# A change to a kernel

A Trainium2 kernel in Tile for eight cores. Each change is traced through the code before it is run; then its result is given, and at the end why.

## The inputs

From the reference program:

~~~python
D_MODEL = 1024
BATCH = 1
SEQ = 2048
DEPTH = 1
D_MIX = D_MODEL
HEAD_DIM = 64
W_A = D_MIX // 4
W_B = D_MIX // 4
W_C = D_MIX - W_A - W_B
N_HEADS_A = W_A // HEAD_DIM
N_Q_HEADS = W_C // HEAD_DIM
GQA_GROUP = 4
N_KV_HEADS = N_Q_HEADS // GQA_GROUP
KV_W = N_KV_HEADS * HEAD_DIM
CHUNK = 128
CONV_WIDTH = 31
CONV_PAD = CONV_WIDTH // 2
WINDOW = 128
BLOCK = 128
N_BUCKETS = 32
MAX_DISTANCE = 128
LN_EPS = 1e-5
NEG_INF = -1e30
DEEPNORM_ALPHA = (2 * DEPTH) ** 0.25
DEEPNORM_BETA = (8 * DEPTH) ** -0.25
SPLITS = (W_A, W_A, W_A,
          W_B, W_B, W_B,
          W_C, KV_W, KV_W, W_C)
D_IN = 3 * W_A + 3 * W_B + 2 * W_C + 2 * KV_W
kernel_name = 'hybrid_gmlp_conformer_swa_deepnorm'
_drawn_inputs = setup_float32
def setup_float32(seed: int = 0) -> dict:
    key = jax.random.key(0)
    ks = jax.random.split(key, 20)
    f32 = jnp.float32
    nrm = lambda k, shape: jax.random.normal(k, shape, f32)
    return {
        'x': nrm(ks[0], (BATCH, SEQ, D_MODEL)),
        'ln_in_g': 1.0 + 0.05 * nrm(ks[1], (D_MODEL,)),
        'ln_in_b': 0.02 * nrm(ks[2], (D_MODEL,)),
        'w_in': nrm(ks[3], (DEPTH, D_MODEL, D_IN)) * D_MODEL ** -0.5,
        'gmlp_ln_g': 1.0 + 0.05 * nrm(ks[4], (DEPTH, W_A)),
        'gmlp_ln_b': 0.02 * nrm(ks[5], (DEPTH, W_A)),
        'w_spatial': nrm(ks[6], (DEPTH, N_HEADS_A, CHUNK, CHUNK)) * CHUNK ** -0.5,
        'b_spatial': 1.0 + 0.1 * nrm(ks[7], (DEPTH, N_HEADS_A, CHUNK)),
        'conv_w': nrm(ks[8], (DEPTH, CONV_WIDTH, W_B)) * CONV_WIDTH ** -0.5,
        'conv_b': 0.02 * nrm(ks[9], (DEPTH, W_B)),
        'conv_ln_g': 1.0 + 0.05 * nrm(ks[10], (DEPTH, W_B)),
        'conv_ln_b': 0.02 * nrm(ks[11], (DEPTH, W_B)),
        'attn_sink': 0.5 * nrm(ks[12], (DEPTH, N_Q_HEADS)),
        'rel_bias': 0.5 * nrm(ks[13], (N_BUCKETS, N_Q_HEADS)),
        'w_out': nrm(ks[14], (DEPTH, D_MIX, D_MODEL)) * (D_MIX ** -0.5) * DEEPNORM_BETA,
        'post_ln_g': 1.0 + 0.05 * nrm(ks[15], (DEPTH, D_MODEL)),
        'post_ln_b': 0.02 * nrm(ks[16], (DEPTH, D_MODEL)),
    }
def setup_float32(seed=0):
    import zlib
    import numpy as np
    out = dict(_drawn_inputs(seed))
    spreads = {}
    factors = {'gmlp_ln_g': 8.0,
     'gmlp_ln_b': 45.328,
     'b_spatial': 5.95,
     'conv_b': 8.0,
     'conv_ln_g': 8.0,
     'conv_ln_b': 43.067,
     'attn_sink': 64.0,
     'rel_bias': 5.396,
     'post_ln_b': 2.861}
    for name, (base, spread) in spreads.items():
        noise = np.random.default_rng([zlib.crc32(name.encode()), seed]).standard_normal(out[name].shape)
        drawn = base * np.exp(spread * noise) if base else spread * noise
        out[name] = __import__('jax').numpy.asarray(drawn.astype(out[name].dtype))
    for name, factor in factors.items():
        out[name] = (out[name] * factor).astype(out[name].dtype)
    return out
def setup_inputs():
    return {k: jnp.asarray(v).astype(jnp.bfloat16) for k, v in setup_float32(0).items()}
~~~

## The kernel

This version passes the check below. Lines that stand in the diff are not repeated here, as marked.

~~~python
import math
import ml_dtypes
import numpy as np
import concourse.bass as bass
from concourse import mybir
from concourse.libnrt import PhysicalAddress, get_dma_mask_from_physical, logical_to_physical_core_id
F32 = mybir.dt.float32
# ... lines 8 to 19 stand in the diff
        b = n
    else:
        v = np.float32(np.log(np.float32(n) / np.float32(8.0))) / np.float32(math.log(128 / 8)) * np.float32(8)
        b = min(8 + int(v), 15)
    return b + (16 if rel > 0 else 0)
def kernel(tc, ins, outs):
    nc = tc.nc
    out = outs[0]
    x = ins["x"][0]
    w_in = ins["w_in"][0]
# ... lines 30 to 36 stand in the diff
    c_bf = nc.inline_tensor(c_np.astype(bf), name="cmat")
    oh = np.zeros((32, 512), np.float32)
    ml = np.zeros((8, 512), np.float32)
    for j in range(511):
        rel = j - 255
        if abs(rel) <= 128:
            oh[_bucket(rel), j] = 1.0
        else:
# ... lines 45 to 118 stand in the diff
        nc.sync.dma_start(out=wo[64:128, 4:8, :], in_=w_out[768:1024].rearrange("(k p) n -> p k n", p=64))
# ... lines 120 to 392 stand in the diff
~~~

## The check

Each version is built for the chip and then run in the instruction-level simulator with its race detector on. The run must end, and the outputs must be finite and agree with the reference within bounds. A version can fail by a data race, a semaphore race, a deadlock, NaN or inf, wrong values, a read of memory that it has not written, or a refusal by the build. The simulator fills memory that was never written with NaN and refuses most reads of bytes that still belong to an earlier tile. Tile gives a tile its slot at its first write; tiles of one tag take their slots in the order in which the code first writes them, while other ready work may be reordered; a deadlock over slots is found when the kernel is built.

## Change 1, to the kernel above

~~~diff
--- before.py
+++ after.py
@@ -8,12 +8,13 @@
 BF = mybir.dt.bfloat16
 ACT = mybir.ActivationFunctionType
 OP = mybir.AluOpType
-AX = mybir.AxisListType
 NEG = -1e30
 EPS = 1e-5
 ALPHA = 2.0 ** 0.25
+SP = mybir.EngineType.SP
+POOL = mybir.EngineType.Pool
 def input_shard_spec():
-    return {}
+    return {"x": (None, ("core_a", "core_b", "hbm"), None)}
 def _bucket(rel):
     n = abs(rel)
     if n < 8:
@@ -30,7 +31,7 @@
     w_out = ins["w_out"][0]
     bf = ml_dtypes.bfloat16
     ident_np = np.eye(128, dtype=np.float32)
-    c_np = np.zeros((128, 384), np.float32)
+    c_np = np.zeros((128, 288), np.float32)
     c_np[:, 0:128] = ident_np
     c_np[:, 128:256] = ident_np[:, ::-1]
     c_np[:, 256:288] = np.tile(np.eye(32, dtype=np.float32), (4, 1))
@@ -45,74 +46,168 @@
             ml[:, j] = NEG
     ml[:, 511] = NEG
     oh_d = nc.inline_tensor(oh.astype(bf), name="onehot")
-    ml_d = nc.inline_tensor(ml.astype(np.float32), name="maskline")
-    fl = np.zeros((8, 128, 4), np.float32)
-    fl[0, :, 0] = NEG
-    fl[7, :, 1] = NEG
-    fl[:, :, 2:4] = 1.0
-    fl[0, :, 2] = 0.0
-    fl[7, :, 3] = 0.0
-    fl_d = nc.inline_tensor(fl, name="flags")
+    ml_d = nc.inline_tensor(ml.astype(bf), name="maskline")
     with (
         tc.sbuf_pool(name="sb", bufs=1) as sb,
         tc.sbuf_pool(name="wk", bufs=2) as wk,
         tc.psum_pool(name="ps", bufs=1) as ps,
-        tc.dram_pool(name="dr", bufs=1) if False else tc.tile_pool(name="dr", bufs=1, space=bass.MemoryType.DRAM) as dr,
+        tc.tile_pool(name="dr", bufs=1, space=bass.MemoryType.DRAM) as dr,
+        tc.manual_schedule(engines={SP}),
     ):
         def ptile(tag, bufs, shape, dt=F32):
             return ps.tile(shape, dt, name=tag, tag=tag, bufs=bufs)
         def pA(shape, dt=F32):
-            return ptile("pA", 4, shape, dt)
-        pid = nc.sync.partition_id()
-        xs = sb.tile([128, 4, 1024], BF, name="xs")
-        xv = x.rearrange("(n p) d -> n p d", p=128)
-        tl = [(pid * 2 + 15) % 16, pid * 2, pid * 2 + 1, (pid * 2 + 2) % 16]
-        for i in (1, 2, 0, 3):
-            nc.sync.dma_start(out=xs[:, i, :], in_=xv[bass.ds(tl[i], 1)].rearrange("o p d -> p (o d)"))
-        cm = sb.tile([128, 384], BF, name="cm")
-        nc.scalar.dma_start(out=cm[:], in_=c_bf[:, :])
-        ident = cm[:, 0:128]
-        jrev = cm[:, 128:256]
-        eye32 = cm[:, 256:288]
+            return ptile("pA", 3, shape, dt)
+        mm = nc.tensor.matmul
+        xs = sb.tile([128, 2, 1024], BF, name="xs")
+        for i in range(2):
+            nc.sync.dma_start(out=xs[:, i, :], in_=x[i * 128:(i + 1) * 128, :])
+        cm = sb.tile([128, 288], BF, name="cm")
+        oht = sb.tile([32, 512], BF, name="oht")
+        mlt = sb.tile([8, 512], BF, name="mlt")
+        rb = sb.tile([32, 8], BF, name="rb")
         vrow = sb.tile([32, 128], BF, name="vrow")
         nc.vector.memset(vrow[:], 0.0)
+        nc.scalar.dma_start(out=oht[:], in_=oh_d[:, :])
+        nc.scalar.dma_start(out=rb[:], in_=ins["rel_bias"][:, :])
+        nc.scalar.dma_start(out=mlt[:], in_=ml_d[:, :])
+        nc.scalar.dma_start(out=cm[:], in_=c_bf[:, :])
         nc.scalar.dma_start(out=vrow[0:8, :], in_=ins["ln_in_g"].rearrange("(k p) -> k p", p=128))
         nc.scalar.dma_start(out=vrow[8:16, :], in_=ins["ln_in_b"].rearrange("(k p) -> k p", p=128))
         nc.scalar.dma_start(out=vrow[16:18, :], in_=ins["conv_b"][0].rearrange("(k p) -> k p", p=128))
         nc.scalar.dma_start(out=vrow[18:20, :], in_=ins["conv_ln_g"][0].rearrange("(k p) -> k p", p=128))
         nc.scalar.dma_start(out=vrow[20:22, :], in_=ins["conv_ln_b"][0].rearrange("(k p) -> k p", p=128))
-        nc.scalar.dma_start(out=vrow[22:26, :], in_=ins["b_spatial"][0])
+        ident = cm[:, 0:128]
+        jrev = cm[:, 128:256]
+        eye32 = cm[:, 256:288]
         wt = sb.tile([128, 8, 2816], BF, name="wt")
         wv = w_in.rearrange("(k p) n -> p k n", p=128)
         def wload(a, b):
             nc.sync.dma_start(out=wt[:, :, a:b], in_=wv[:, :, a:b])
+        wload(2048, 2304)
+        zt0 = sb.tile([128, 1], F32, name="zt0")
+        nc.vector.memset(zt0[:], 0.0)
+        gl0 = sb.tile([128, 1], BF, name="gl0")
+        nc.scalar.activation(gl0[:], zt0[:], ACT.Gelu_apprx_tanh)
+        mhalf = sb.tile([128, 2], F32, name="mhalf")
+        nc.gpsimd.memset(mhalf[:], -0.5)
+        ones = sb.tile([128, 128], BF, name="ones")
+        nc.gpsimd.memset(ones[:], 1.0 / 256.0)
+        one1 = sb.tile([128, 128], BF, name="one1")
+        nc.gpsimd.memset(one1[:], 1.0)
+        wl = sb.tile([8, 8, 4, 32], BF, name="wl")
+        nc.gpsimd.memset(wl[:].rearrange("u g s c -> u (g s c)").bitcast(F32), 0.0)
+        kvy = sb.tile([128, 4, 288], BF, name="kvy")
+        for b in (0, 3):
+            nc.gpsimd.memset(kvy[:, b, :], 0.0)
+            nc.gpsimd.memset(kvy[:, b, 287:288], NEG)
+        nc.gpsimd.memset(kvy[:, 1:3, 286:288], 0.0)
+        pl = pA([8, 512])
+        mm(pl[:], lhsT=rb[:], rhs=oht[:], start=True, stop=True)
+        lin = sb.tile([8, 512], BF, name="lin")
+        nc.vector.tensor_tensor(lin[:], pl[:], mlt[:], op=OP.add)
+        lind = dr.tile([8, 512], BF, name="lind")
+        nc.sync.dma_start(out=lind[:], in_=lin[:])
+        wload(768, 1280)
         wload(0, 512)
-        oht = sb.tile([32, 512], BF, name="oht")
-        nc.scalar.dma_start(out=oht[:], in_=oh_d[:, :])
-        mlt = sb.tile([8, 512], F32, name="mlt")
-        nc.scalar.dma_start(out=mlt[:], in_=ml_d[:, :])
-        rb = sb.tile([32, 8], BF, name="rb")
-        nc.scalar.dma_start(out=rb[:], in_=ins["rel_bias"][:, :])
-        flg = sb.tile([128, 4], F32, name="flg")
-        nc.sync.dma_start(out=flg[:], in_=fl_d[bass.ds(pid, 1)].rearrange("o p f -> p (o f)"))
-        wload(1536, 2304)
+        bt = sb.tile([128, 8, 640], BF, name="bt")
+        la = lind[:]
+        nc.sync.dma_start(out=bt[:, :, 128:512], in_=bass.AP(la.tensor, la.offset, [[1, 128], [512, 8], [1, 384]]))
         sink = sb.tile([128, 8], BF, name="sink")
-        nc.scalar.dma_start(out=sink[:], in_=ins["attn_sink"][0].partition_broadcast(128))
+        nc.sync.dma_start(out=sink[:], in_=ins["attn_sink"][0].partition_broadcast(128))
+        wload(1536, 2048)
+        bsr = sb.tile([1, 4, 128], BF, name="bsr")
+        nc.sync.dma_start(out=bsr[:], in_=ins["b_spatial"][:, :, :])
         wsr = sb.tile([128, 4, 128], BF, name="wsr")
-        nc.scalar.dma_start(out=wsr[:], in_=ins["w_spatial"][0].rearrange("h i j -> i h j"))
+        nc.sync.dma_start(out=wsr[:], in_=ins["w_spatial"][0].rearrange("h i j -> i h j"))
         gAb = sb.tile([128, 2, 256], BF, name="gAb")
-        nc.scalar.dma_start(out=gAb[:, 0, :], in_=ins["gmlp_ln_g"][0].partition_broadcast(128))
-        nc.scalar.dma_start(out=gAb[:, 1, :], in_=ins["gmlp_ln_b"][0].partition_broadcast(128))
-        wl = sb.tile([8, 8, 4, 32], BF, name="wl")
-        nc.vector.memset(wl[:], 0.0)
+        nc.sync.dma_start(out=gAb[:, 0, :], in_=ins["gmlp_ln_g"][0].partition_broadcast(128))
+        nc.sync.dma_start(out=gAb[:, 1, :], in_=ins["gmlp_ln_b"][0].partition_broadcast(128))
         cw = ins["conv_w"][0]
         for s in range(4):
             nu = 8 if s < 3 else 7
-            nc.scalar.dma_start(out=wl[0:nu, :, s, :], in_=cw[s::4].rearrange("u (g c) -> u g c", c=32))
-        wload(768, 1280)
+            nc.sync.dma_start(out=wl[0:nu, :, s, :], in_=cw[s::4].rearrange("u (g c) -> u g c", c=32))
         wload(2304, 2816)
+        xh = sb.tile([128, 2, 1024], BF, name="xh")
+        xT = sb.tile([128, 8, 256], BF, name="xT")
+        def rstd_of(var_ap, n, tag, eps=EPS):
+            v = wk.tile([128, n], F32, name=tag + "v")
+            nc.vector.tensor_scalar(v[:], var_ap, eps, None, op0=OP.add)
+            r = wk.tile([128, n], F32, name=tag + "r")
+            nc.gpsimd.tensor_tensor(r[:], v[:], mhalf[:, 0:n], op=OP.pow)
+            return r
+        pv = pA([128, 32], BF)
+        nc.tensor.transpose(pv[:], vrow[:], ident[0:32, 0:32])
+        fv = sb.tile([128, 32], F32, name="fv")
+        nc.vector.tensor_copy(fv[:], pv[:])
+        for i in range(2):
+            st = wk.tile([128, 2, 6], F32, name="st")
+            for h in range(2):
+                nc.vector.bn_stats(st[:, h, :], xs[:, i, h * 512:(h + 1) * 512])
+            mv = wk.tile([128, 2], F32, name="mv")
+            nc.vector.bn_aggr(mv[:], st[:])
+            r = rstd_of(mv[:, 1:2], 1, "ln")
+            nc.vector.tensor_scalar(xh[:, i, :], xs[:, i, :], mv[:, 0:1], r[:, 0:1], op0=OP.subtract, op1=OP.mult)
+            pt = pA([128, 8, 128], BF)
+            for k in range(8):
+                nc.tensor.transpose(pt[:, k, :], xh[:, i, k * 128:(k + 1) * 128], ident)
+            for k in range(8):
+                o = xT[:, k, i * 128:(i + 1) * 128]
+                if k in (1, 4, 6):
+                    nc.scalar.activation(o, pt[:, k, :], ACT.Identity, bias=fv[:, 8 + k:9 + k], scale=fv[:, k:k + 1])
+                else:
+                    nc.vector.tensor_scalar(o, pt[:, k, :], fv[:, k:k + 1], fv[:, 8 + k:9 + k], op0=OP.mult, op1=OP.add)
+        pvv = pA([128, 2, 128])
+        for i in range(2):
+            for k in range(8):
+                mm(pvv[:, i, :], lhsT=xT[:, k, i * 128:(i + 1) * 128], rhs=wt[:, k, 2176:2304], start=(k == 0), stop=(k == 7))
+        nc.scalar.copy(kvy[:, 1:3, 128:256], pvv[:])
+        pk = pA([128, 2, 128])
+        for k in range(8):
+            mm(pk[:].rearrange("p a b -> p (a b)"), lhsT=wt[:, k, 2048:2176], rhs=xT[:, k, :], start=(k == 0), stop=(k == 7))
+        nc.vector.tensor_copy(kvy[:, 1:3, 0:128], pk[:])
+        def fproj(w0):
+            p = pA([128, 2, 256])
+            for ct in range(2):
+                for k in range(8):
+                    mm(p[:, ct, :], lhsT=wt[:, k, w0 + ct * 128:w0 + ct * 128 + 128], rhs=xT[:, k, :], start=(k == 0), stop=(k == 7))
+            return p
+        y = sb.tile([128, 2, 288], BF, name="y")
+        nc.vector.memset(y[:, :, 286:288], 0.0)
+        pb = fproj(1024)
+        pa = fproj(768)
+        thb = wk.tile([128, 2, 256], BF, name="tha")
+        nc.scalar.activation(thb[:], pb[:], ACT.Tanh, scale=0.5)
+        nc.vector.scalar_tensor_tensor(y[:, :, 15:271], thb[:], 1.0, pa[:], op0=OP.add, op1=OP.mult)
+        nc.gpsimd.tensor_copy(kvy[:, 1, 256:286].rearrange("p (a b) -> p a b", a=2), y[:, :, 15:30])
+        nc.gpsimd.tensor_copy(kvy[:, 2, 256:286].rearrange("p (a b) -> p a b", a=2), y[:, :, 256:271])
+        halo = [kvy[:, 0, :], kvy[:, 3, :]]
+        with tc.collective(replica_groups=[list(range(8))], shared_outs=halo, sems=1, alternate_barrier_sems=True) as cc:
+            for arm in tc.SwitchCoreId([POOL]):
+                rk = arm.logical % 8
+                base = arm.logical - rk
+                ph = [logical_to_physical_core_id(base + q, arm.node_id_4, trn_type="TRN2") for q in range(8)]
+                inc = 0
+                for nb, dst, src in ((rk - 1, 0, 1), (rk + 1, 3, 2)):
+                    if 0 <= nb < 8:
+                        pa_ = PhysicalAddress.from_phys(ph[nb], node_id=arm.node_id_4)
+                        cc.remote_dma(kvy[:, dst, :], kvy[:, src, :], remote_sem=cc.sems[0], pid=pa_.pnc, routing_id=pa_.rid,
+                                      dma_engine_mask=get_dma_mask_from_physical(arm.pa.phys, ph[nb]))
+                        inc += bin(get_dma_mask_from_physical(ph[nb], ph[rk])).count("1")
+                cc.wait_inc(cc.sems[0], inc, acquire=halo)
+        nc.gpsimd.tensor_copy(y[:, :, 0:15], kvy[:, 3, 256:286].rearrange("p (a b) -> p a b", a=2))
+        nc.gpsimd.tensor_copy(y[:, :, 271:286], kvy[:, 0, 256:286].rearrange("p (a b) -> p a b", a=2))
+        flg = sb.tile([128, 2], F32, name="flg")
+        nc.gpsimd.tensor_copy(flg[:, 0:1], kvy[:, 0, 287:288])
+        nc.gpsimd.tensor_copy(flg[:, 1:2], kvy[:, 3, 287:288])
+        yd = dr.tile([256, 288], BF, name="yd")
+        nc.sync.dma_start(out=yd[:].rearrange("(t p) n -> p t n", p=128), in_=y[:])
         wload(512, 768)
         wload(1280, 1536)
+        y4 = sb.tile([128, 8, 284], BF, name="y4")
+        ya_ = yd[:]
+        for s in range(4):
+            nc.sync.dma_start(out=y4[32 * s:32 * s + 32], in_=bass.AP(ya_.tensor, ya_.offset + s, [[288, 32], [288 * 32, 8], [1, 284]]))
         wo = sb.tile([128, 8, 1024], BF, name="wo")
         nc.sync.dma_start(out=wo[:, 0:4, :], in_=w_out[0:512].rearrange("(k p) n -> p k n", p=128))
         nc.sync.dma_start(out=wo[0:64, 4:8, :], in_=w_out[512:768].rearrange("(k p) n -> p k n", p=64))
@@ -120,273 +215,218 @@
         gpb = sb.tile([128, 2, 1024], BF, name="gpb")
         nc.sync.dma_start(out=gpb[:, 0, :], in_=ins["post_ln_g"][0].partition_broadcast(128))
         nc.sync.dma_start(out=gpb[:, 1, :], in_=ins["post_ln_b"][0].partition_broadcast(128))
-        mhalf = sb.tile([128, 256], F32, name="mhalf")
-        nc.gpsimd.memset(mhalf[:], -0.5)
-        ones = sb.tile([128, 128], BF, name="ones")
-        nc.gpsimd.memset(ones[:], 1.0 / 256.0)
-        ots = []
-        for c in range(2):
-            t = sb.tile([128, 8, 1024], BF, name=f"ot{c}")
-            nc.gpsimd.memset(t[:].rearrange("p r d -> p (r d)").bitcast(F32), 0.0)
-            ots.append(t)
-        xh = sb.tile([128, 4, 1024], BF, name="xh")
-        xT = sb.tile([128, 8, 512], BF, name="xT")
-        def rstd_of(var_ap, shape, tag, eps=EPS):
-            v = wk.tile(shape, F32, name=tag + "v")
-            nc.vector.tensor_scalar(v[:], var_ap, eps, None, op0=OP.add)
-            r = wk.tile(shape, F32, name=tag + "r")
-            nc.gpsimd.tensor_tensor(r[:], v[:], mhalf[:, 0:shape[1]], op=OP.pow)
-            return r
-        def ln_tile(i):
-            st = wk.tile([128, 2, 6], F32, name="st")
-            for h in range(2):
-                nc.vector.bn_stats(st[:, h, :], xs[:, i, h * 512:(h + 1) * 512])
-            mv = wk.tile([128, 2], F32, name="mv")
-            nc.vector.bn_aggr(mv[:], st[:])
-            r = rstd_of(mv[:, 1:2], [128, 1], "ln")
-            nc.vector.tensor_scalar(xh[:, i, :], xs[:, i, :], mv[:, 0:1], r[:, 0:1], op0=OP.subtract, op1=OP.mult)
-        pv = pA([128, 32], BF)
-        nc.tensor.transpose(pv[:], vrow[:], ident[0:32, 0:32])
-        fv = sb.tile([128, 32], F32, name="fv")
-        nc.vector.tensor_copy(fv[:], pv[:])
-        def xpose(tiles, dst):
-            for k0 in (0, 4):
-                pt = pA([128, 4, 256], BF)
-                for k in range(4):
-                    for j, i in enumerate(tiles):
-                        nc.tensor.transpose(pt[:, k, j * 128:(j + 1) * 128], xh[:, i, (k0 + k) * 128:(k0 + k + 1) * 128], ident)
-                for k in range(4):
-                    kk = k0 + k
-                    o = dst(kk)
-                    i_ = pt[:, k, :]
-                    if len(o.shape) == 3:
-                        i_ = i_.rearrange("p (a b) -> p a b", a=2)
-                    if k % 2 == 0:
-                        nc.vector.tensor_scalar(o, i_, fv[:, kk:kk + 1], fv[:, 8 + kk:9 + kk], op0=OP.mult, op1=OP.add)
-                    else:
-                        nc.scalar.activation(o, i_, ACT.Identity, bias=fv[:, 8 + kk:9 + kk], scale=fv[:, kk:kk + 1])
-        ln_tile(1)
-        ln_tile(2)
-        xpose([1, 2], lambda k: xT[:, k, 128:384])
-        ln_tile(0)
-        ln_tile(3)
-        xpose([0, 3], lambda k: xT[:, k, :].rearrange("p (a b) -> p a b", a=4)[:, 0:4:3, :])
-        ug = sb.tile([128, 2, 512], BF, name="ug")
-        for c in range(2):
-            pu = pA([128, 512])
-            for k in range(8):
-                nc.tensor.matmul(pu[:], lhsT=xT[:, k, 128 + c * 128:256 + c * 128], rhs=wt[:, k, 0:512], start=(k == 0), stop=(k == 7))
-            nc.scalar.activation(ug[:, c, :], pu[:], ACT.Gelu_apprx_tanh)
-        pl = pA([8, 512])
-        nc.tensor.matmul(pl[:], lhsT=rb[:], rhs=oht[:], start=True, stop=True)
-        lin = sb.tile([8, 512], BF, name="lin")
-        nc.vector.tensor_tensor(lin[:], pl[:], mlt[:], op=OP.add)
-        lind = dr.tile([8, 512], BF, name="lind")
-        nc.sync.dma_start(out=lind[:], in_=lin[:])
-        bt = sb.tile([128, 2, 8, 384], BF, name="bt")
-        la = lind[:]
-        for c in range(2):
-            nc.sync.dma_start(out=bt[:, c, :, :], in_=bass.AP(la.tensor, la.offset, [[1, 128], [512, 8], [1, 384]]))
-        nc.gpsimd.tensor_scalar(bt[:, 0, :, 0:128], bt[:, 0, :, 0:128], flg[:, 0:1], None, op0=OP.add)
-        nc.gpsimd.tensor_scalar(bt[:, 1, :, 256:384], bt[:, 1, :, 256:384], flg[:, 1:2], None, op0=OP.add)
-        nsink = sb.tile([128, 8], F32, name="nsink")
-        nc.vector.tensor_scalar(nsink[:], sink[:], -1.0, None, op0=OP.mult)
-        kT = sb.tile([128, 512], BF, name="kT")
-        pk = pA([128, 512])
-        for k in range(8):
-            nc.tensor.matmul(pk[:], lhsT=wt[:, k, 2048:2176], rhs=xT[:, k, :], start=(k == 0), stop=(k == 7))
-        nc.vector.tensor_copy(kT[:], pk[:])
+        pu = fproj(0)
+        ug = sb.tile([128, 2, 256], BF, name="ug")
+        nc.scalar.activation(ug[:], pu[:], ACT.Gelu_apprx_tanh)
+        pav = pA([128, 2, 256])
+        av = sb.tile([128, 2, 256], BF, name="av")
+        for c in range(2):
+            for k in range(8):
+                mm(pav[:, c, :], lhsT=xT[:, k, c * 128:(c + 1) * 128], rhs=wt[:, k, 256:512], start=(k == 0), stop=(k == 7))
+        nc.scalar.activation(av[:], pav[:], ACT.Gelu_apprx_tanh)
         qT = sb.tile([128, 4, 2, 128], BF, name="qT")
         for t in range(4):
             pq = pA([128, 2, 128])
             for k in range(8):
                 for g in range(2):
                     w0 = 1536 + 256 * g + 64 * t
-                    nc.tensor.matmul(pq[64 * g:64 * g + 64].rearrange("p a b -> p (a b)"), lhsT=wt[:, k, w0:w0 + 64], rhs=xT[:, k, 128:384],
-                                     start=(k == 0), stop=(k == 7), tile_position=(0, 64 * g), skip_group_check=True)
+                    mm(pq[64 * g:64 * g + 64].rearrange("p a b -> p (a b)"), lhsT=wt[:, k, w0:w0 + 64], rhs=xT[:, k, :],
+                       start=(k == 0), stop=(k == 7), tile_position=(0, 64 * g), skip_group_check=True)
             nc.scalar.activation(qT[:, t, :, ::-1], pq[:], ACT.Copy, scale=0.125)
-        v_sb = sb.tile([128, 4, 128], BF, name="v_sb")
-        pvv = pA([128, 4, 128])
-        for i in range(4):
-            for k in range(8):
-                nc.tensor.matmul(pvv[:, i, :], lhsT=xT[:, k, i * 128:(i + 1) * 128], rhs=wt[:, k, 2176:2304], start=(k == 0), stop=(k == 7))
-        nc.vector.tensor_copy(v_sb[:], pvv[:])
-        y = sb.tile([128, 2, 288], BF, name="y")
-        nc.vector.memset(y[:, :, 286:288], 0.0)
+        nsink = sb.tile([128, 8], F32, name="nsink")
+        nc.vector.tensor_scalar(nsink[:], sink[:], -1.0, None, op0=OP.mult)
+        sh = []
+        for h in range(8):
+            t = sb.tile([128, 385], F32, name=f"sh{h}")
+            nc.gpsimd.tensor_copy(t[:, 384:385], nsink[:, h:h + 1])
+            sh.append(t)
+        nc.vector.tensor_scalar(bt[:, :, 512:640], bt[:, :, 128:256], flg[:, 1:2], None, op0=OP.add)
+        nc.vector.tensor_scalar(bt[:, :, 0:128], bt[:, :, 384:512], flg[:, 0:1], None, op0=OP.add)
+        yT = sb.tile([128, 8, 256], BF, name="yT")
+        cgs = sb.tile([128, 4, 256], BF, name="cgs")
+        def cgate(t):
+            pg = pA([128, 256])
+            for k in range(8):
+                for g in range(2):
+                    w0 = 2304 + 256 * g + 64 * t
+                    mm(pg[64 * g:64 * g + 64, :], lhsT=wt[:, k, w0:w0 + 64], rhs=xT[:, k, :],
+                       start=(k == 0), stop=(k == 7), tile_position=(0, 64 * g), skip_group_check=True)
+            th = wk.tile([128, 256], BF, name="thg")
+            nc.scalar.activation(th[:], pg[:], ACT.Tanh, scale=0.5)
+            nc.vector.scalar_tensor_tensor(cgs[:, t, :], th[:], 1.0, pg[:], op0=OP.add, op1=OP.mult)
+        def attn(c, t):
+            w0 = 1 if c == 0 else 0
+            b0 = 256 if c == 0 else 0
+            nm = wk.tile([128, 2], F32, name="nm", bufs=4)
+            rs = wk.tile([128, 2], F32, name="rs", bufs=4)
+            p_sb = wk.tile([128, 2, 385], BF, name="p_sb", bufs=3)
+            for g in range(2):
+                h = t + 4 * g
+                pss = ptile("pS", 2, [128, 3, 128])
+                mm(pss[:], lhsT=qT[64 * g:64 * g + 64, t, c, :], rhs=kvy[64 * g:64 * g + 64, w0:w0 + 3, 0:128], start=True, stop=True)
+                nc.vector.tensor_tensor_reduce(sh[h][:, 0:384], pss[:].rearrange("p a b -> p (a b)"), bt[:, h, b0:b0 + 384], -1.0, nsink[:, h:h + 1], OP.add, OP.min, nm[:, g:g + 1])
+                nc.scalar.activation(p_sb[:, g, :], sh[h][:], ACT.Exp, bias=nm[:, g:g + 1], scale=-1.0, accum_out=rs[:, g:g + 1])
+            rc = wk.tile([128, 2], F32, name="rc", bufs=4)
+            nc.vector.reciprocal(rc[:], rs[:])
+            pTs = wk.tile([128, 2, 3, 128], BF, name="pTs", bufs=2)
+            for g in range(2):
+                dg = wk.tile([128, 128], BF, name="dg", bufs=4)
+                nc.vector.tensor_scalar(dg[:], jrev, rc[:, g:g + 1], None, op0=OP.mult)
+                pT = ptile("pT", 2, [128, 3, 128])
+                for kb in range(3):
+                    mm(pT[:, kb, :], lhsT=p_sb[:, g, kb * 128:(kb + 1) * 128], rhs=dg[:], start=True, stop=True)
+                if g == 0:
+                    nc.vector.tensor_copy(pTs[:, g], pT[:])
+                else:
+                    nc.scalar.copy(pTs[:, g], pT[:])
+            po = ptile("pO", 1, [128, 128])
+            for kb in range(3):
+                for g in range(2):
+                    mm(po[64 * g:64 * g + 64, :], lhsT=kvy[:, w0 + kb, 128 + 64 * g:192 + 64 * g], rhs=pTs[:, g, kb, :],
+                       start=(kb == 0), stop=(kb == 2), tile_position=(0, 64 * g), skip_group_check=True)
+            if c == 0:
+                cgate(t)
+            nc.vector.scalar_tensor_tensor(yT[:, 4 + t, c * 128:(c + 1) * 128], po[:], 0.5 / ALPHA, cgs[:, t, c * 128:(c + 1) * 128], op0=OP.mult, op1=OP.mult)
+        ots = []
+        for c in range(2):
+            t = sb.tile([128, 8, 1024], BF, name=f"ot{c}")
+            for q in range(8):
+                nc.gpsimd.memset(t[:, q, :].bitcast(F32), 0.0)
+            ots.append(t)
+        for t in range(4):
+            attn(0, t)
+        agT = sb.tile([128, 2, 256], BF, name="agT")
+        def gate(w0, dst):
+            pg = fproj(w0)
+            th = wk.tile([128, 2, 256], BF, name="tha")
+            nc.scalar.activation(th[:], pg[:], ACT.Tanh, scale=0.5)
+            nc.vector.scalar_tensor_tensor(dst[:], th[:], 1.0, pg[:], op0=OP.add, op1=OP.mult)
+        gate(512, agT)
+        gu = sb.tile([128, 2, 256], BF, name="gu")
+        nc.gpsimd.tensor_tensor(gu[:], ug[:], agT[:], op=OP.mult)
+        pws = pA([128, 4, 128], BF)
+        for h in range(4):
+            nc.tensor.transpose(pws[:, h, :], wsr[:, h, :], ident)
+        wsT = sb.tile([128, 4, 128], BF, name="wsT")
+        nc.scalar.copy(wsT[:], pws[:])
+        mvA = sb.tile([128, 2, 2], F32, name="mvA")
+        for c in range(2):
+            st = wk.tile([128, 6], F32, name="stv")
+            nc.vector.bn_stats(st[:], av[:, c, :])
+            nc.vector.bn_aggr(mvA[:, c, :], st[:])
+        rA = rstd_of(mvA[:, :, 1], 2, "lv")
+        vg = sb.tile([128, 2, 256], BF, name="vg")
+        for c in range(2):
+            nc.vector.tensor_scalar(vg[:, c, :], av[:, c, :], mvA[:, c, 0:1], rA[:, c:c + 1], op0=OP.subtract, op1=OP.mult)
+        nc.gpsimd.tensor_tensor(vg[:], vg[:], gAb[:, 0:1, :].to_broadcast([128, 2, 256]), op=OP.mult)
+        nc.gpsimd.tensor_tensor(vg[:], vg[:], gAb[:, 1:2, :].to_broadcast([128, 2, 256]), op=OP.add)
+        psp = pA([128, 2, 256])
         for ct in range(2):
-            pa = pA([128, 512])
-            pb = pA([128, 512])
-            for k in range(8):
-                nc.tensor.matmul(pb[:, 0:286], lhsT=wt[:, k, 1024 + ct * 128:1152 + ct * 128], rhs=xT[:, k, 113:399], start=(k == 0), stop=(k == 7))
-            for k in range(8):
-                nc.tensor.matmul(pa[:, 0:286], lhsT=wt[:, k, 768 + ct * 128:896 + ct * 128], rhs=xT[:, k, 113:399], start=(k == 0), stop=(k == 7))
-            th = wk.tile([128, 286], BF, name="thb")
-            nc.scalar.activation(th[:], pb[:, 0:286], ACT.Tanh, scale=0.5)
-            nc.vector.scalar_tensor_tensor(y[:, ct, 0:286], th[:], 1.0, pa[:, 0:286], op0=OP.add, op1=OP.mult)
-        nc.vector.tensor_scalar(y[:, :, 0:15], y[:, :, 0:15], flg[:, 2:3], None, op0=OP.mult)
-        nc.vector.tensor_scalar(y[:, :, 271:286], y[:, :, 271:286], flg[:, 3:4], None, op0=OP.mult)
-        yd = dr.tile([256, 288], BF, name="yd")
-        nc.sync.dma_start(out=yd[:].rearrange("(t p) n -> p t n", p=128), in_=y[:])
-        y4 = sb.tile([128, 8, 284], BF, name="y4")
-        ya_ = yd[:]
-        for s in range(4):
-            nc.sync.dma_start(out=y4[32 * s:32 * s + 32], in_=bass.AP(ya_.tensor, ya_.offset + s, [[288, 32], [288 * 32, 8], [1, 284]]))
+            for c in range(2):
+                for hf in range(2):
+                    h = 2 * ct + hf
+                    o = psp[64 * hf:64 * hf + 64, ct, c * 128:(c + 1) * 128]
+                    mm(o, lhsT=vg[:, c, h * 64:(h + 1) * 64], rhs=wsT[:, h, :], start=True, stop=False, tile_position=(0, 64 * hf), skip_group_check=True)
+                    mm(o, lhsT=one1[0:1, 0:64], rhs=bsr[0:1, h, :], start=False, stop=True, tile_position=(0, 64 * hf), skip_group_check=True)
+        nc.vector.scalar_tensor_tensor(yT[:, 0:2, :], psp[:], 0.5 / ALPHA, gu[:], op0=OP.mult, op1=OP.mult)
+        bgT = sb.tile([128, 2, 256], BF, name="bgT")
+        gate(1280, bgT)
         pw = pA([128, 8, 8], BF)
         for g in range(8):
             nc.tensor.transpose(pw[:, g, :], wl[:, g].rearrange("u s c -> u (s c)"), ident[0:8, 0:8])
         wcol = sb.tile([128, 64], BF, name="wcol")
         nc.vector.tensor_scalar(wcol[:], pw[:].rearrange("p g u -> p (g u)"), 0.5, None, op0=OP.mult)
         w4 = sb.tile([128, 64, 32], BF, name="w4")
-        nc.gpsimd.tensor_tensor(w4[:], wcol[:].unsqueeze(2).to_broadcast([128, 64, 32]), eye32.unsqueeze(1).to_broadcast([128, 64, 32]), op=OP.mult)
-        yT = sb.tile([128, 8, 256], BF, name="yT")
-        cgs = sb.tile([128, 4, 256], BF, name="cgs")
-        for t in range(4):
-            pg = pA([128, 256])
-            for k in range(8):
-                for g in range(2):
-                    w0 = 2304 + 256 * g + 64 * t
-                    nc.tensor.matmul(pg[64 * g:64 * g + 64, :], lhsT=wt[:, k, w0:w0 + 64], rhs=xT[:, k, 128:384],
-                                     start=(k == 0), stop=(k == 7), tile_position=(0, 64 * g), skip_group_check=True)
-            th = wk.tile([128, 256], BF, name="thg")
-            nc.scalar.activation(th[:], pg[:], ACT.Tanh, scale=0.5)
-            nc.vector.scalar_tensor_tensor(cgs[:, t, :], th[:], 1.0, pg[:], op0=OP.add, op1=OP.mult)
-        agb = sb.tile([128, 2, 256], BF, name="agb")
-        pg = pA([128, 2, 256])
-        for c in range(2):
-            for k in range(8):
-                nc.tensor.matmul(pg[:, c, :], lhsT=xT[:, k, 128 + c * 128:256 + c * 128], rhs=wt[:, k, 512:768], start=(k == 0), stop=(k == 7))
-        th = wk.tile([128, 2, 256], BF, name="tha")
-        nc.scalar.activation(th[:], pg[:], ACT.Tanh, scale=0.5)
-        nc.vector.scalar_tensor_tensor(agb[:], th[:], 1.0, pg[:], op0=OP.add, op1=OP.mult)
-        bgs = sb.tile([128, 2, 256], BF, name="bgs")
-        pg = pA([128, 2, 256])
-        for ct in range(2):
-            for k in range(8):
-                nc.tensor.matmul(pg[:, ct, :], lhsT=wt[:, k, 1280 + ct * 128:1408 + ct * 128], rhs=xT[:, k, 128:384], start=(k == 0), stop=(k == 7))
-        th = wk.tile([128, 2, 256], BF, name="tha")
-        nc.scalar.activation(th[:], pg[:], ACT.Tanh, scale=0.5)
-        nc.vector.scalar_tensor_tensor(bgs[:], th[:], 1.0, pg[:], op0=OP.add, op1=OP.mult)
-        pws = pA([128, 4, 128], BF)
-        for h in range(4):
-            nc.tensor.transpose(pws[:, h, :], wsr[:, h, :], ident)
-        wsT = sb.tile([128, 4, 128], BF, name="wsT")
-        nc.scalar.copy(wsT[:], pws[:])
-        for c in range(2):
-            st = wk.tile([128, 6], F32, name="stv")
-            nc.vector.bn_stats(st[:], ug[:, c, 256:512])
-            mv = wk.tile([128, 2], F32, name="mvv")
-            nc.vector.bn_aggr(mv[:], st[:])
-            r = rstd_of(mv[:, 1:2], [128, 1], "lv")
-            vh = wk.tile([128, 256], BF, name="vh")
-            nc.vector.tensor_scalar(vh[:], ug[:, c, 256:512], mv[:, 0:1], r[:, 0:1], op0=OP.subtract, op1=OP.mult)
-            vg = wk.tile([128, 256], BF, name="vg")
-            nc.gpsimd.tensor_tensor(vg[:], vh[:], gAb[:, 0, :], op=OP.mult)
-            nc.gpsimd.tensor_tensor(vg[:], vg[:], gAb[:, 1, :], op=OP.add)
-            psp = pA([128, 4, 64])
-            for h in range(4):
-                nc.tensor.matmul(psp[:, h, :], lhsT=wsT[:, h, :], rhs=vg[:, h * 64:(h + 1) * 64], start=True, stop=True)
-            t1 = wk.tile([128, 4, 64], BF, name="t1")
-            nc.vector.tensor_tensor(t1[:], psp[:], fv[:, 22:26].unsqueeze(2).to_broadcast([128, 4, 64]), op=OP.add)
-            gu = wk.tile([128, 256], BF, name="gu")
-            nc.gpsimd.tensor_tensor(gu[:], ug[:, c, 0:256], agb[:, c, :], op=OP.mult)
-            ya = wk.tile([128, 256], BF, name="ya")
-            nc.vector.tensor_tensor(ya[:], t1[:].rearrange("p h d -> p (h d)"), gu[:], op=OP.mult)
-            pya = pA([128, 2, 128], BF)
-            for j in range(2):
-                nc.tensor.transpose(pya[:, j, :], ya[:, j * 128:(j + 1) * 128], ident)
-            nc.vector.tensor_scalar(yT[:, 0:2, c * 128:(c + 1) * 128], pya[:], 0.5 / ALPHA, None, op0=OP.mult)
+        for q in range(4):
+            qs = slice(q * 16, q * 16 + 16)
+            nc.gpsimd.tensor_tensor(w4[:, qs, :], wcol[:, qs].unsqueeze(2).to_broadcast([128, 16, 32]), eye32.unsqueeze(1).to_broadcast([128, 16, 32]), op=OP.mult)
         pc = pA([128, 2, 256])
         for ct in range(2):
             for u in range(8):
                 for i in range(4):
                     g = ct * 4 + i
-                    nc.tensor.matmul(pc[32 * i:32 * i + 32, ct, :], lhsT=w4[:, g * 8 + u, :], rhs=y4[:, g, 4 * u:4 * u + 256],
-                                     start=(u == 0), stop=(u == 7), tile_position=(0, 32 * i), skip_group_check=True)
+                    mm(pc[32 * i:32 * i + 32, ct, :], lhsT=w4[:, g * 8 + u, :], rhs=y4[:, g, 4 * u:4 * u + 256],
+                       start=(u == 0), stop=(u == 7), tile_position=(0, 32 * i), skip_group_check=True)
         cv = sb.tile([128, 2, 256], BF, name="cv")
         for ct in range(2):
             nc.scalar.activation(cv[:, ct, :], pc[:, ct, :], ACT.Identity, bias=fv[:, 16 + ct:17 + ct])
         pm = pA([128, 256])
         for ct in range(2):
-            nc.tensor.matmul(pm[:], lhsT=ones[:], rhs=cv[:, ct, :], start=(ct == 0), stop=(ct == 1))
+            mm(pm[:], lhsT=ones[:], rhs=cv[:, ct, :], start=(ct == 0), stop=(ct == 1))
         cc_ = sb.tile([128, 2, 256], BF, name="cc_")
         nc.vector.tensor_tensor(cc_[:], cv[:], pm[:].unsqueeze(1).to_broadcast([128, 2, 256]), op=OP.subtract)
         sq = sb.tile([128, 2, 256], BF, name="sq")
         nc.scalar.activation(sq[:], cc_[:], ACT.Square)
-        pvr = pA([128, 256])
-        for ct in range(2):
-            nc.tensor.matmul(pvr[:], lhsT=ones[:], rhs=sq[:, ct, :], start=(ct == 0), stop=(ct == 1))
-        r = rstd_of(pvr[:], [128, 256], "cvr")
+        pvr = pA([128, 2])
+        for c in range(2):
+            for ct in range(2):
+                mm(pvr[:, c:c + 1], lhsT=sq[:, ct, c * 128:(c + 1) * 128], rhs=ones[:, 0:1], start=(ct == 0), stop=(ct == 1))
+        rB = rstd_of(pvr[:], 2, "cvr")
+        dB = sb.tile([128, 2, 128], BF, name="dB")
+        for c in range(2):
+            nc.vector.tensor_scalar(dB[:, c, :], ident, rB[:, c:c + 1], None, op0=OP.mult)
+        prb = pA([128, 256])
+        mm(prb[:], lhsT=one1[:], rhs=dB[:].rearrange("p a b -> p (a b)"), start=True, stop=True)
         cn = sb.tile([128, 2, 256], BF, name="cn")
-        nc.vector.tensor_tensor(cn[:], cc_[:], r[:].unsqueeze(1).to_broadcast([128, 2, 256]), op=OP.mult)
+        nc.vector.tensor_tensor(cn[:], cc_[:], prb[:].unsqueeze(1).to_broadcast([128, 2, 256]), op=OP.mult)
+        gbB = sb.tile([128, 4], F32, name="gbB")
+        nc.vector.tensor_scalar(gbB[:], fv[:, 18:22], 0.25 / ALPHA, None, op0=OP.mult)
         zb = sb.tile([128, 2, 256], BF, name="zb")
         for ct in range(2):
-            nc.vector.tensor_scalar(zb[:, ct, :], cn[:, ct, :], fv[:, 18 + ct:19 + ct], fv[:, 20 + ct:21 + ct], op0=OP.mult, op1=OP.add)
+            nc.vector.tensor_scalar(zb[:, ct, :], cn[:, ct, :], gbB[:, ct:ct + 1], gbB[:, 2 + ct:3 + ct], op0=OP.mult, op1=OP.add)
         th = wk.tile([128, 2, 256], BF, name="tha")
-        nc.scalar.activation(th[:], zb[:], ACT.Tanh, scale=0.5)
+        nc.scalar.activation(th[:], zb[:], ACT.Tanh, scale=2.0 * ALPHA)
         sz = sb.tile([128, 2, 256], BF, name="sz")
         nc.vector.scalar_tensor_tensor(sz[:], th[:], 1.0, zb[:], op0=OP.add, op1=OP.mult)
-        nc.vector.scalar_tensor_tensor(yT[:, 2:4, :], sz[:], 0.25 / ALPHA, bgs[:], op0=OP.mult, op1=OP.mult)
-        with tc.collective(replica_groups=[list(range(8))], shared_outs=[t[:] for t in ots], sems=2) as cc:
-            for c in range(2):
-                for t in range(4):
-                    sms = []
-                    nm = wk.tile([128, 2], F32, name="nm", bufs=4)
-                    rs = wk.tile([128, 2], F32, name="rs", bufs=4)
-                    p_sb = wk.tile([128, 2, 385], BF, name="p_sb", bufs=2)
-                    for g in range(2):
-                        h = t + 4 * g
-                        pss = ptile("pS", 2, [128, 384])
-                        nc.tensor.matmul(pss[:], lhsT=qT[64 * g:64 * g + 64, t, c, :], rhs=kT[64 * g:64 * g + 64, c * 128:c * 128 + 384], start=True, stop=True)
-                        s_sb = wk.tile([128, 385], F32, name="s_sb", bufs=3)
-                        nc.gpsimd.tensor_copy(s_sb[:, 384:385], nsink[:, h:h + 1])
-                        nc.vector.tensor_tensor_reduce(s_sb[:, 0:384], pss[:], bt[:, c, h, :], -1.0, nsink[:, h:h + 1], OP.add, OP.min, nm[:, g:g + 1])
-                        nc.scalar.activation(p_sb[:, g, :], s_sb[:], ACT.Exp, bias=nm[:, g:g + 1], scale=-1.0, accum_out=rs[:, g:g + 1])
-                    rc = wk.tile([128, 2], F32, name="rc", bufs=4)
-                    nc.vector.reciprocal(rc[:], rs[:])
-                    pTs = wk.tile([128, 2, 3, 128], BF, name="pTs", bufs=2)
-                    for g in range(2):
-                        dg = wk.tile([128, 128], BF, name="dg", bufs=4)
-                        nc.vector.tensor_scalar(dg[:], jrev, rc[:, g:g + 1], None, op0=OP.mult)
-                        pT = ptile("pT", 1, [128, 3, 128])
-                        for kb in range(3):
-                            nc.tensor.matmul(pT[:, kb, :], lhsT=p_sb[:, g, kb * 128:(kb + 1) * 128], rhs=dg[:], start=True, stop=True)
-                        if g == 0:
-                            nc.vector.tensor_copy(pTs[:, g], pT[:])
-                        else:
-                            nc.scalar.copy(pTs[:, g], pT[:])
-                    po = ptile("pO", 1, [128, 128])
-                    for kb in range(3):
-                        for g in range(2):
-                            nc.tensor.matmul(po[64 * g:64 * g + 64, :], lhsT=v_sb[:, c + kb, 64 * g:64 * g + 64], rhs=pTs[:, g, kb, :],
-                                             start=(kb == 0), stop=(kb == 2), tile_position=(0, 64 * g), skip_group_check=True)
-                    nc.vector.scalar_tensor_tensor(yT[:, 4 + t, c * 128:(c + 1) * 128], po[:], 0.5 / ALPHA, cgs[:, t, c * 128:(c + 1) * 128], op0=OP.mult, op1=OP.mult)
-                st = wk.tile([128, 2, 6], F32, name="stz")
-                pz = []
+        nc.vector.tensor_tensor(yT[:, 2:4, :], sz[:], bgT[:], op=OP.mult)
+        def outproj(c):
+            pz = []
+            for n in range(2):
+                pzn = pA([128, 512])
+                pz.append(pzn)
+                for k in range(4):
+                    mm(pzn[:], lhsT=yT[:, k, c * 128:(c + 1) * 128], rhs=wo[:, k, n * 512:(n + 1) * 512], start=(k == 0), stop=False, skip_group_check=True)
+                for k in range(4):
+                    mm(pzn[:, k * 128:(k + 1) * 128], lhsT=xT[:, 4 * n + k, c * 128:(c + 1) * 128], rhs=ident, start=False, stop=False, skip_group_check=True)
+            for k in range(4, 8):
                 for n in range(2):
-                    pzn = pA([128, 512])
-                    pz.append(pzn)
-                    for k in range(8):
-                        nc.tensor.matmul(pzn[:], lhsT=yT[:, k, c * 128:(c + 1) * 128], rhs=wo[:, k, n * 512:(n + 1) * 512], start=(k == 0), stop=False, skip_group_check=True)
-                    for k in range(4):
-                        nc.tensor.matmul(pzn[:, k * 128:(k + 1) * 128], lhsT=xT[:, 4 * n + k, 128 + c * 128:256 + c * 128], rhs=ident, start=False, stop=(k == 3), skip_group_check=True)
-                    nc.vector.bn_stats(st[:, n, :], pzn[:])
-                mv = wk.tile([128, 2], F32, name="mvz")
-                nc.vector.bn_aggr(mv[:], st[:])
-                r = rstd_of(mv[:, 1:2], [128, 1], "lz", eps=EPS / (ALPHA * ALPHA))
-                zo = sb.tile([128, 1024], BF, name=f"zo{c}")
-                for n in range(2):
-                    sl = slice(n * 512, (n + 1) * 512)
-                    zt = wk.tile([128, 512], BF, name="zt")
-                    nc.vector.scalar_tensor_tensor(zt[:], pz[n][:], mv[:, 0:1], gpb[:, 0, sl], op0=OP.subtract, op1=OP.mult)
-                    nc.vector.scalar_tensor_tensor(zo[:, sl], zt[:], r[:, 0:1], gpb[:, 1, sl], op0=OP.mult, op1=OP.add)
-                for arm in tc.SwitchCoreId([mybir.EngineType.Pool]):
+                    mm(pz[n][:], lhsT=yT[:, k, c * 128:(c + 1) * 128], rhs=wo[:, k, n * 512:(n + 1) * 512], start=False, stop=(k == 7), skip_group_check=True)
+            st = wk.tile([128, 2, 6], F32, name="stz")
+            for n in range(2):
+                nc.vector.bn_stats(st[:, n, :], pz[n][:])
+            mv = wk.tile([128, 2], F32, name="mvz")
+            nc.vector.bn_aggr(mv[:], st[:])
+            r = rstd_of(mv[:, 1:2], 1, "lz", eps=EPS / (ALPHA * ALPHA))
+            nmr = wk.tile([128, 1], F32, name="nmr")
+            nc.vector.scalar_tensor_tensor(nmr[:], mv[:, 0:1], -1.0, r[:], op0=OP.mult, op1=OP.mult)
+            zo = sb.tile([128, 1024], BF, name=f"zo{c}")
+            zt = wk.tile([128, 512], BF, name="zt")
+            nc.scalar.activation(zt[:], pz[1][:], ACT.Identity, bias=nmr[:, 0:1], scale=r[:, 0:1])
+            zu = wk.tile([128, 512], BF, name="zu")
+            nc.vector.scalar_tensor_tensor(zu[:], pz[0][:], mv[:, 0:1], gpb[:, 0, 0:512], op0=OP.subtract, op1=OP.mult)
+            nc.vector.scalar_tensor_tensor(zo[:, 0:512], zu[:], r[:, 0:1], gpb[:, 1, 0:512], op0=OP.mult, op1=OP.add)
+            zw = wk.tile([128, 512], BF, name="zw")
+            nc.vector.tensor_tensor(zw[:], zt[:], gpb[:, 0, 512:1024], op=OP.mult)
+            nc.vector.tensor_tensor(zo[:, 512:1024], zw[:], gpb[:, 1, 512:1024], op=OP.add)
+            return zo
+        ov = out[0].rearrange("(r c p) d -> p r c d", p=128, c=2)
+        with tc.collective(replica_groups=[list(range(8))], shared_outs=[t[:] for t in ots], sems=3, alternate_barrier_sems=True) as cc:
+            def send(zo, c, a, b, sem):
+                for arm in tc.SwitchCoreId([POOL]):
                     rk = arm.logical % 8
                     base = arm.logical - rk
                     ph = [logical_to_physical_core_id(base + q, arm.node_id_4, trn_type="TRN2") for q in range(8)]
                     dst = PhysicalAddress.from_phys(ph[0], node_id=arm.node_id_4)
-                    cc.remote_dma(ots[c][:, rk, :], zo[:], remote_sem=cc.sems[c], pid=dst.pnc, routing_id=dst.rid,
+                    cc.remote_dma(ots[c][:, rk, a:b], zo[:, a:b], remote_sem=sem, pid=dst.pnc, routing_id=dst.rid,
                                   dma_engine_mask=get_dma_mask_from_physical(arm.pa.phys, ph[0]))
                     if rk == 0:
                         inc = sum(bin(get_dma_mask_from_physical(q, ph[0])).count("1") for q in ph)
-                        cc.wait_inc(cc.sems[c], inc, acquire=[ots[c][:]])
-                nc.sync.dma_start(out=out[0].rearrange("(r c p) d -> p r c d", p=128, c=2)[:, :, c, :], in_=ots[c][:])
+                        cc.wait_inc(sem, inc, acquire=[ots[c][:, :, a:b]])
+                nc.sync.dma_start(out=ov[:, :, c, a:b], in_=ots[c][:, :, a:b])
+            zo = outproj(0)
+            send(zo, 0, 0, 1024, cc.sems[0])
+            for t in range(4):
+                attn(1, t)
+            zo = outproj(1)
+            send(zo, 1, 0, 512, cc.sems[1])
+            send(zo, 1, 512, 1024, cc.sems[2])
~~~

### Trace

1. Hunks in order.
- Header: `AX` goes, `SP` and `POOL` come; `x` is sharded.
- Constants: `c_np` narrows to 288 columns, `ml_d` becomes bf16, and the flags tensor goes.
- Setup: `tc.manual_schedule(engines={SP})`, pA from 4 to 3 slots, `xs` with two blocks, and new `one1`, `kvy`, `bsr`, wide `bt`.
- Front: LN on two blocks, K and V into `kvy`, `y` over 256 tokens, a halo collective with one semaphore, and `flg` from column 287.
- Attention: `sh0..7`, ring-ordered keys, pT with 2 slots, `cgate` inside `attn(0,t)`.
- Gate branch feature-major; bias by a K=1 matmul; conv variance through `pvr`, `dB`, `prb`.
- Output: split accumulation, half the normalisation on ScalarE, three send semaphores.

2. Names and x. No printed line uses `AX`, `ml`'s old fp32 tile or the old `flg_d`. `x[i * 128:(i + 1) * 128, :]` for i = 0, 1 needs 256 local rows; 2048/8 = 256. Whether "core_a", "core_b", "hbm" gives shard r to logical rank r is the builder's, and no printed line settles it. The output order `(r c p)` and the neighbours `rk - 1`, `rk + 1` both assume it.

3. Is every byte of `kvy` written? Slots 0 and 3 are memset whole, then column 287 gets NEG. Slots 1 and 2 get 0:128 from `pk`, 128:256 from `pvv`, 256:286 from two GpSimd copies, 286:288 from a memset. All 288 are covered before sending.

4. Direction of the halo. `(rk - 1, 0, 1)` sends the own first block to the left core's slot 0; `(rk + 1, 3, 2)` sends the last block to the right core's slot 3. So slot 0 holds the right neighbour and slot 3 the left. Rank 0 gets only slot 0 and keeps NEG in slot 3; rank 7 keeps NEG in slot 0; rank 4 gets both, with flags 0. Conv tails: `y[:, :, 0:15]` reads slot 3, the left core's `y[:, :, 256:271]`, its last 15 tokens. `y[:, :, 271:286]` reads slot 0, the right core's first 15. Both agree, and the ends stay zero.

5. Can the wait pass early? `inc` sums the mask bits for each existing sender, so at rank 4 only both senders' full counts meet it. The Trainium skill's DMA page warns that two DMAs sharing a semaphore make an intermediate value meaningless; only the full total is waited for here, and nothing later uses this semaphore. The landed data is acquired as `halo`, the two slots read afterwards. The slots' memsets precede the collective that declares them in `shared_outs`; its entry barrier is not printed, though each core's arrival there is what allows neighbours to write. Sources, slots 1 and 2, are never rewritten.

6. Keys against biases. `bt` 128:512 holds left, centre, right. 512:640 is left plus `flg[:, 1:2]` and 0:128 is right plus `flg[:, 0:1]`. For c=0 the slots 1, 2, 3 are centre, right, left against 256:640. For c=1 the slots 0, 1, 2 are right, left, centre against 0:384. Both match. A missing block has zero K and V and a bias near -1e30 or -2e30, finite in bf16, so exp gives 0. `sh[h]` column 384 is written once; the first 384 are rewritten per call, and Tile orders that against the earlier Exp.

7. DRAM patterns: `bt` reaches 127 + 3584 + 383 = 4094 of 4096. `y4` at s=3 ends at column 3 + 283 = 286 of 288, and `y` 286:288 is memset. Both are inside.

8. PSUM. Tags: pA 3, pS 2, pT 2, pO 1, eight banks. Largest tiles: `[128, 2, 256]` fp32 and `[128, 8, 128]` bf16, 2 KiB each. Could three pA slots lock? Order: pl, pv, two pt, pvv, pk, pb, pa, pu, pav, four pq, four pg, gate, pws, psp, gate, pw, pc, pm, pvr, prb, then pairs pz. pb and pa are held together with one slot spare, and their reader needs only these. Each pz pair waits for `yT`, whose producers precede it; `attn(1,t)` takes no pA. pO is read after `cgs`, whose `cgate` needs only pA and the loaded weights. No cycle.

9. SP's fixed order. `lind` waits for `lin`, fed by the Activation queue's loads and PE. `yd` waits for the halo, whose producers need 2048:2304 and 768:1280, both loaded earlier. 512:768 and 1280:1536 come after `yd`, and their first users follow `attn(0, t)`, itself behind the halo. The out stores come last and wait for sends that depend on nothing later on SP.

10. Accumulation flags. In `psp` each start matmul is followed at once by its bias matmul. The Trainium skill's PSUM page says a start clears bits, not data, over the bank and its quadrants, so finished neighbours survive. `pvr` closes column 0 before column 1 starts. `pc` interleaves four distinct quadrants, ct=0 finished first. In `outproj` each bank has one start at k=0; all later matmuls add, with the two banks separate.

11. Is the K=1 bias matmul legal? Operands are `one1[0:1, 0:64]` and `bsr[0:1, h, :]`, both on partition 0, output on 64 partitions at 64·hf, so the position (0, 64·hf) matches the start partitions. Both matmuls into one region start at row 0, so they are not disjoint row tiles running side by side. How the builder sizes that tile is unprinted; a small risk of refusal remains.

12. Arithmetic. `psp[d, i]` = Σ vg[j, d]·w[h, i, j] + b[h, i], channel ct·128 + hf·64 + d, matching `gu`. Conv: `zb` is z·0.25/α, tanh at 2α·zb is tanh(z/2), so `sz` is 0.5/α·silu(z); times `bgT` = 2·silu gives silu·silu/α, as before. `prb` sums a diagonal, giving each token's rstd in bf16, a relative error near 2^-9. ScalarE's half computes r·z − mean·r. `fv` 18:22 holds gain then bias, matching `gbB`.

13. Operands. GpSimd touches SBUF only. Each VectorE op has one PSUM tensor at most: `pss` with `bt`, `pa` with `thb`, `prb` with `cc_`. `mhalf` has two columns and n is 1 or 2.

14. Space. Large tiles: wt 45056, ots 32768, wo 16384, sh 12320, bt 10240. With all other `sb` tiles the sum is about 182 KB, and `wk` adds about 19 KB: near 201,000 of about 212,800 bytes, a margin above 5 KiB.

15. Output. Columns 0:512 and 512:1024 of `ots[1]` use separate semaphores, and each acquire covers exactly the stored slice. `zo0` and `zo1` are separate tiles.

16. No fault was found. The riskiest access is the reading of `kvy` slots 0 and 3 after remote writes; `cc.wait_inc(cc.sems[0], inc, acquire=halo)` closes it with the full count. Remaining doubt lies with the shard order, two collectives' barriers and the K=1 tile. The forecast is a pass.

Verdict before the run: it passes the check (chance of passing: 80 in 100).

### Result

The version passed the check.

## Why change 1 passed

A near version read memory that it had not written, or went out of bounds:

~~~text
concourse.bass_interp.WorkerFailure: Worker process crashed during simulation: 1 (exit code 1), 2 (exit code 1), 3 (exit code 1), 4 (exit code 1), 5 (exit code 1), 6 (exit code 1), 7 (exit code 1), 8 (exit code 1)
Worker 1 raised RuntimeError: Attempt to read data for sbuf tensor cgs_1865 (id: 56) accessed memory that's uninitialized
(The other workers' errors are in this exception's `raised`, and on stderr.)
~~~

From that version to this one:

~~~diff
--- before.py
+++ after.py
@@ -285,4 +285,6 @@
                     mm(po[64 * g:64 * g + 64, :], lhsT=kvy[:, w0 + kb, 128 + 64 * g:192 + 64 * g], rhs=pTs[:, g, kb, :],
                        start=(kb == 0), stop=(kb == 2), tile_position=(0, 64 * g), skip_group_check=True)
+            if c == 0:
+                cgate(t)
             nc.vector.scalar_tensor_tensor(yT[:, 4 + t, c * 128:(c + 1) * 128], po[:], 0.5 / ALPHA, cgs[:, t, c * 128:(c + 1) * 128], op0=OP.mult, op1=OP.mult)
         ots = []
@@ -294,5 +296,4 @@
         for t in range(4):
             attn(0, t)
-            cgate(t)
         agT = sb.tile([128, 2, 256], BF, name="agT")
         def gate(w0, dst):
~~~

The likeliest place to break was `cgs`. It was already one tile, filled a `t` at a time before the attention; the change moves that filling inside the attention loop, and the `yT` line in `attn` reads `cgs[:, t, c * 128:(c + 1) * 128]`.

In the passing version `if c == 0: cgate(t)` stands just before that read. `cgate(t)` writes `cgs[:, t, :]`, all 256 columns, so `attn(0, t)` reads written bytes. `attn(1, t)` reads columns 128 to 255 of the same row, written in the earlier c == 0 call.

The near version called `cgate(t)` after `attn(0, t)` returned. In program order the `yT` read of row `t` then came before any write of it. Tile derives dependencies from the accesses in the order the code traces them, so no write preceded this read for it to wait on. The simulator stopped with "sbuf tensor cgs_1865 (id: 56) accessed memory that's uninitialized". The message names the tensor but not the instruction; the `yT` line is the only printed reader of `cgs`.

The rule comes from the message and the check: a read traced before its write finds unwritten memory. The halo is separately held by `cc.wait_inc(cc.sems[0], inc, acquire=halo)`: it stops no engine by itself; this core's later reads and writes of the two acquired slots wait, after the join for the largest count over the arms.

The trace in hindsight. The forecast was right. Step 8 touched the deciding place with "pO is read after `cgs`, whose `cgate` needs only pA", but as a slot question; no step asked whether row `t` of `cgs` is written before its read, nor that `attn(1, t)` relies on the c == 0 call. Step 16 ranked the halo first instead.

Step 8's "Each pz pair waits for `yT`, whose producers precede it; `attn(1,t)` takes no pA" holds, since `cgate` runs only for c == 0. Step 2 misnames one thing: the old flags tensor is `fl_d`, not `flg_d`; no line of the new version uses `fl_d`, so its point stands. 

Steps 2 and 4 rest on the unprinted shard order, step 11 on the builder's tile choice, and step 14 on a partly unlisted sum. The pass settles shard order and the K=1 matmul for build and simulator; the chip was not run.

To carry over. When a producer of a per-iteration tile is moved into or beside the loop that reads it, check in traced order that each row is written before its first read, and which earlier call supplies later reads.
